# A change to a kernel

A Trainium2 kernel in Tile. Each change is traced through the code before it is run; then its result is given, and at the end why.

## The inputs

From the reference program:

~~~python
D_MODEL = 1024
BATCH = 1
SEQ = 256
DEPTH = 2
DEC_BATCH = 8
DEC_SEQ = 4
PAST_LEN = 2048
PAGE_SIZE = 128
N_MIXERS = 2
N_CONV_LAYERS = (DEPTH + 1) // 2
N_NSA_LAYERS = DEPTH // 2
D_FF = 2816
CONV_W = 3
N_HEADS = 16
HEAD_DIM = D_MODEL // N_HEADS
N_KV_HEADS = 4
GROUP = N_HEADS // N_KV_HEADS
KV_W = N_KV_HEADS * HEAD_DIM
NSA_IN = N_HEADS * HEAD_DIM + 6 * KV_W + 3 * N_HEADS
L_CMP = 32
L_SEL = 64
TOP_N = 16
WINDOW = 512
Q_CHUNK = 16
NORM_EPS = 1e-6
FORCE_BONUS = 1e4
NEG = -1e30
kernel_name = "conv_nsa_macaron_hybrid_step"
_drawn_inputs = setup_inputs
def setup_inputs(seed: int = 0) -> dict:
    key = jax.random.key(seed)
    ks = iter(jax.random.split(key, 32))
    n_pages = PAST_LEN // PAGE_SIZE
    n_used = DEC_BATCH * n_pages
    n_phys = (n_used * 5) // 4
    wb = min(WINDOW, PAST_LEN)
    def nrm(shape, scale):
        return jax.random.normal(next(ks), shape, jnp.float32) * scale
    def gain(shape):
        return 1.0 + nrm(shape, 0.02)
    page_table = jax.random.permutation(next(ks), n_phys)[:n_used].astype(jnp.int32).reshape(DEC_BATCH, n_pages)
    return {
        "x_prompt": nrm((BATCH, SEQ, D_MODEL), 1.0),
        "x_sample": nrm((DEC_BATCH, DEC_SEQ, D_MODEL), 1.0),
        "state_conv": nrm((N_CONV_LAYERS, DEC_BATCH, CONV_W - 1, D_MODEL), 1.0),
        "cache_cmp_kv": nrm((N_NSA_LAYERS, n_phys, PAGE_SIZE, 2, N_KV_HEADS, HEAD_DIM), 1.0),
        "cache_sel_kv": nrm((N_NSA_LAYERS, n_phys, PAGE_SIZE, 2, N_KV_HEADS, HEAD_DIM), 1.0),
        "cache_win_kv": nrm((N_NSA_LAYERS, DEC_BATCH, wb, 2, N_KV_HEADS, HEAD_DIM), 1.0),
        "page_table": page_table,
        "norm_ffa": gain((DEPTH, D_MODEL)),
        "w_ffa_gu": nrm((DEPTH, D_MODEL, 2 * D_FF), D_MODEL ** -0.5),
        "w_ffa_down": nrm((DEPTH, D_FF, D_MODEL), D_FF ** -0.5),
        "norm_mix": gain((DEPTH, D_MODEL)),
        "norm_ffb": gain((DEPTH, D_MODEL)),
        "w_ffb_gu": nrm((DEPTH, D_MODEL, 2 * D_FF), D_MODEL ** -0.5),
        "w_ffb_down": nrm((DEPTH, D_FF, D_MODEL), D_FF ** -0.5),
        "w_conv_in": nrm((N_CONV_LAYERS, D_MODEL, 3 * D_MODEL), D_MODEL ** -0.5),
        "w_conv": nrm((N_CONV_LAYERS, CONV_W, D_MODEL), CONV_W ** -0.5),
        "w_conv_out": nrm((N_CONV_LAYERS, D_MODEL, D_MODEL), D_MODEL ** -0.5),
        "w_nsa_in": nrm((N_NSA_LAYERS, D_MODEL, NSA_IN), D_MODEL ** -0.5),
        "pe_cmp": nrm((N_NSA_LAYERS, L_CMP, HEAD_DIM), 0.1),
        "w_cmp_k1": nrm((N_NSA_LAYERS, L_CMP, HEAD_DIM, HEAD_DIM), (L_CMP * HEAD_DIM) ** -0.5),
        "w_cmp_k2": nrm((N_NSA_LAYERS, HEAD_DIM, HEAD_DIM), HEAD_DIM ** -0.5),
        "w_cmp_v1": nrm((N_NSA_LAYERS, L_CMP, HEAD_DIM, HEAD_DIM), (L_CMP * HEAD_DIM) ** -0.5),
        "w_cmp_v2": nrm((N_NSA_LAYERS, HEAD_DIM, HEAD_DIM), HEAD_DIM ** -0.5),
        "w_nsa_out": nrm((N_NSA_LAYERS, N_HEADS * HEAD_DIM, D_MODEL), (N_HEADS * HEAD_DIM) ** -0.5),
        "norm_final": gain((D_MODEL,)),
    }
def setup_inputs(seed=0):
    import zlib
    import numpy as np
    out = dict(_drawn_inputs(seed))
    spreads = {}
    factors = {'cache_sel_kv': 2.949,
     'norm_ffa': 4.115,
     'norm_ffb': 7.029,
     'pe_cmp': 13.178,
     'norm_final': 8.112,
     'w_cmp_v1': 4.313,
     'w_cmp_v2': 3.862}
    for name, (base, spread) in spreads.items():
        noise = np.random.default_rng([zlib.crc32(name.encode()), seed]).standard_normal(out[name].shape)
        drawn = base * np.exp(spread * noise) if base else spread * noise
        out[name] = __import__('jax').numpy.asarray(drawn.astype(out[name].dtype))
    for name, factor in factors.items():
        out[name] = (out[name] * factor).astype(out[name].dtype)
    return out
~~~

## The kernel

This version passes the check below. Parts that the changes do not touch are left out, as marked.

~~~python
from contextlib import ExitStack, contextmanager
import concourse.bass as bass
import concourse.tile as tile
from concourse import mybir
from concourse._compat import with_exitstack
F32 = mybir.dt.float32
F32R = mybir.dt.float32r
I32 = mybir.dt.int32
AF = mybir.ActivationFunctionType
OP = mybir.AluOpType
AX = mybir.AxisListType
PSUM = bass.MemoryType.PSUM
P = 128
D = 1024
KD = D // P
FF = 2816
NF = FF // P
NP = 256
NB = 8
NT = 4
NS = NB * NT
N = NP + NS
KV = 4
HD = 64
PAGE = 128
NPG = 16
FILL = 0.19
EPS = 1e-6
NEG = -1e30
SCALE = HD ** -0.5
N_IN = 2608
UE = NP + 2 + NB * (NT + 2)
RAW, SPLIT, PAGES = 5, 4, 3
V_FFA, V_MIX, V_FFB, V_FIN, V_CONV, V_PE = 0, 16, 32, 48, 56, 80
class Weights:
    AHEAD = 2
    def __init__(self, nc, raw, split, bufs):
        self.nc, self.raw, self.split, self.bufs = nc, raw, split, bufs
        self.chunks, self.units = [], []
        self.loaded = self.done = self.used = 0
        self.live = 0
        self.left = {}
        self.tiles, self.parts = {}, {}
        self.stop = None
    def chunk(self, loads, nk, cols):
        self.chunks.append((loads, nk, cols))
        return len(self.chunks) - 1
    def unit(self, c, view):
        self.units.append((c, view))
        self.left[c] = self.left.get(c, 0) + 1
    def load_ahead(self):
        end = len(self.chunks) if self.stop is None else self.stop
        while self.loaded < end and self.live < self.bufs:
            loads, nk, cols = self.chunks[self.loaded]
            t = self.raw.tile([P, 2048], F32, name="raw")
            v = t[:, :nk * cols].rearrange("p (k c) -> p k c", c=cols)
            for put, src in loads:
                self.nc.sync.dma_start(put(v), src)
            self.tiles[self.loaded] = v
            self.loaded += 1
            self.live += 1
    def convert(self):
        c, view = self.units[self.done]
        v = view(self.tiles[c])
        hi, lo = [self.split.tile([P, 1024], F32R, name=n) for n in ("whi", "wlo")]
        n = 1
        for x in v.shape[1:]:
            n *= x
        parts = []
        for t in (hi, lo):
            t = t[:, :n]
            if len(v.shape) == 4:
                t = t.rearrange("p (k a c) -> p k a c", a=v.shape[2], c=v.shape[3])
            else:
                t = t.rearrange("p (k c) -> p k c", c=v.shape[2])
            parts.append(t)
        self.nc.scalar.activation(parts[0], v, AF.Copy)
        self.nc.vector.tensor_sub(parts[1], v, parts[0])
        nk = v.shape[1]
        self.parts[self.done] = [t[:, :n].rearrange("p (k c) -> p k c", k=nk) for t in (hi, lo)]
        self.done += 1
        self.left[c] -= 1
        if not self.left[c]:
            del self.tiles[c]
            self.live -= 1
            self.load_ahead()
    def ahead(self):
        self.load_ahead()
        while self.done < len(self.units) and self.done <= self.used + self.AHEAD:
            if self.units[self.done][0] not in self.tiles:
                break
            self.convert()
    def next(self):
        self.ahead()
        r = self.parts.pop(self.used)
        self.used += 1
        return r
@with_exitstack
def tile_step(ctx, tc, x_prompt, x_sample, state_conv, cache_cmp, cache_sel, cache_win, page_table,
              norm_ffa, w_ffa_gu, w_ffa_down, norm_mix, norm_ffb, w_ffb_gu, w_ffb_down,
              w_conv_in, w_conv, w_conv_out, w_nsa_in, pe_cmp, w_cmp_k1, w_cmp_k2, w_cmp_v1, w_cmp_v2,
              w_nsa_out, norm_final,
              y_prompt, y_sample, conv_p, conv_s, cmp_p, cmp_s, sel_p, sel_s, win_p, win_s):
    nc = tc.nc
    const = ctx.enter_context(tc.tile_pool(name="const", bufs=1))
    raw = ctx.enter_context(tc.tile_pool(name="raw", bufs=RAW))
    split = ctx.enter_context(tc.tile_pool(name="split", bufs=SPLIT))
    tmp = ctx.enter_context(tc.tile_pool(name="tmp", bufs=1))
    ctx.enter_context(tc.manual_schedule())
    banks = {}
    @contextmanager
    def psum_banks(**counts):
        with tc.tile_pool(name="psum", bufs=2, space=PSUM) as pool:
            banks.update(pool=pool, **counts)
            yield
    def bank(name):
        return banks["pool"].tile([P, 512], F32, name=name, bufs=banks[name])
    def mmb():
        return bank("mm")
    def trb():
        return bank("tr")
    def accb():
        return bank("acc")
    def mm(out, lhsT, rhs, start, stop):
        nc.tensor.matmul(out, lhsT, rhs, start=start, stop=stop, skip_group_check=True)
    vec = const.tile([96, P], F32, name="vec")
    xp_in = x_prompt.rearrange("b (a p) d -> p (b a) d", p=P)
    xs_in = x_sample.rearrange("b t d -> (b t) d")
    xnat = raw.tile([P, 2048], F32, name="raw")
    xv = xnat.rearrange("p (a d) -> p a d", a=2)
    xsn = raw.tile([P, 2048], F32, name="raw")
    nc.sync.dma_start(xv, xp_in)
    nc.scalar.dma_start(xsn[:NS, :D], xs_in)
    for off, ap in ((V_FFA, norm_ffa), (V_MIX, norm_mix), (V_FFB, norm_ffb), (V_CONV, w_conv[0])):
        n = ap.shape[0] * KD
        nc.scalar.dma_start(vec[off:off + n, :], ap.rearrange("l (k p) -> (l k) p", p=P))
    nc.scalar.dma_start(vec[V_FIN:V_FIN + KD, :], norm_final.rearrange("(k p) -> k p", p=P))
    nc.scalar.dma_start(vec[V_PE:V_PE + 16, :], pe_cmp[0].rearrange("(a b) d -> a (b d)", b=2))
    st_in = raw.tile([P, 2048], F32, name="raw")[:16, :D]
    nc.scalar.dma_start(st_in, state_conv[0].rearrange("b w d -> (b w) d"))
    ptb = const.tile([P, P], I32, name="ptb")
    nc.scalar.dma_start(ptb, bass.AP(tensor=page_table.tensor, offset=page_table.offset, ap=[[0, P], [1, P]]))
    mid = ctx.enter_context(tc.tile_pool(name="mid", bufs=1))
    W2 = const.tile([P, HD], F32, name="W2")
    jp = const.tile([P, P], I32, name="jp")
    nc.gpsimd.iota(jp, pattern=[[1, P]], base=0, channel_multiplier=-1)
    ident = const.tile([P, P], F32, name="ident")
    nc.vector.tensor_scalar(ident, jp, 0.0, None, op0=OP.is_equal)
    ones = const.tile([P, P], F32, name="ones")
    nc.vector.memset(ones, 1.0)
    eps = const.tile([P, 1], F32, name="eps")
    nc.vector.memset(eps, EPS)
    def tr(out, in_):
        k = in_.shape[0]
        nc.tensor.transpose(out, in_, ident[:k, :k])
    W = Weights(nc, raw, split, RAW - 1)
    def cols_of(w2d, cols):
        v = w2d.rearrange("(k p) c -> p k c", p=P)
        return [(lambda t: t, v[:, :, cols:cols + 256])]
    def half(h):
        return lambda v: v[:, :, h * P:(h + 1) * P]
    def plan_ffn(gu, down):
        for f0, f1 in HALVES:
            for f in range(f0, f1, 2):
                g = W.chunk(cols_of(gu, f * P), KD, 256)
                u = W.chunk(cols_of(gu, FF + f * P), KD, 256)
                for h in range(2):
                    W.unit(g, half(h))
                    W.unit(u, half(h))
            m = (f1 - f0) // 2
            dv = down.rearrange("(k p) c -> p k c", p=P)
            for d in range(0, KD, 2):
                cs = [W.chunk([(lambda t: t, dv[:, f0 + i * m:f0 + (i + 1) * m, d * P:d * P + 256])], m, 256)
                      for i in range(2)]
                for h in range(2):
                    for c in cs:
                        W.unit(c, half(h))
    HALVES = ((0, 12), (12, 22))
    def plan_conv():
        for d in range(0, KD, 2):
            for part in (1, 2, 0):
                c = W.chunk(cols_of(w_conv_in[0], part * D + d * P), KD, 256)
                for h in range(2):
                    W.unit(c, half(h))
        for d in range(0, KD, 2):
            c = W.chunk(cols_of(w_conv_out[0], d * P), KD, 256)
            for h in range(2):
                W.unit(c, half(h))
    plan_ffn(w_ffa_gu[0], w_ffa_down[0])
    plan_conv()
    plan_ffn(w_ffb_gu[0], w_ffb_down[0])
    plan_ffn(w_ffa_gu[1], w_ffa_down[1])
    def plan_nsa():
        v = w_nsa_in[0].rearrange("(k p) c -> p k c", p=P)
        for t in range(6):
            c = W.chunk([(lambda t: t, v[:, :, D + t * 256:D + (t + 1) * 256])], KD, 256)
            for h in range(2):
                W.unit(c, half(h))
        c = W.chunk([(lambda t: t, v[:, :, D + 6 * 256:N_IN])], KD, 48)
        W.unit(c, lambda v: v)
        for pr in range(2):
            for gp in range(2):
                loads = []
                for kp in range(2):
                    c0 = (2 * pr + kp) * 256 + gp * P
                    loads.append((lambda t, kp=kp: t[:, :, kp * P:(kp + 1) * P], v[:, :, c0:c0 + P]))
                c = W.chunk(loads, KD, 256)
                for gg in range(2):
                    W.unit(c, lambda v, gg=gg: v.rearrange("p k (kp x) -> p k kp x", kp=2)[:, :, :, gg * HD:(gg + 1) * HD])
        W.attention = len(W.chunks)
        o = w_nsa_out[0].rearrange("(pr kp g d) c -> kp d pr g c", pr=2, kp=2, d=HD)
        for d in range(0, KD, 2):
            loads = []
            for kp in range(2):
                for pr in range(2):
                    loads.append((lambda t, kp=kp, pr=pr: t[kp * HD:(kp + 1) * HD, pr * 4:(pr + 1) * 4],
                                  o[kp, :, pr, :, d * P:d * P + 256]))
            c = W.chunk(loads, KD, 256)
            for h in range(2):
                W.unit(c, half(h))
        W.stop = W.attention
    plan_nsa()
    plan_ffn(w_ffb_gu[1], w_ffb_down[1])
    xT = const.tile([P, KD, N], F32, name="xT")
    xh = const.tile([P, KD, N], F32R, name="xh")
    xl = const.tile([P, KD, N], F32R, name="xl")
    ss = const.tile([P, N], F32, name="ss")
    vecT = const.tile([P, 96], F32, name="vecT")
    sT = const.tile([P, KD, 16], F32, name="sT")
    def vectors():
        pv = trb()
        tr(pv[:, :96], vec)
        nc.vector.tensor_copy(vecT, pv[:, :96])
        ps = trb()
        for d in range(KD):
            tr(ps[:, d * 16:(d + 1) * 16], st_in[:, d * P:(d + 1) * P])
        nc.vector.tensor_copy(sT, ps[:, :KD * 16].rearrange("p (d s) -> p d s", d=KD))
    def gated(d, v):
        g = vecT[:, v + d:v + d + 1]
        nc.scalar.activation(xh[:, d], xT[:, d], AF.Copy, scale=g)
        nc.vector.scalar_tensor_tensor(xl[:, d], xT[:, d], g, xh[:, d], op0=OP.mult, op1=OP.subtract)
        sq = tmp.tile([P, N], F32, name="sq", bufs=2)
        nc.scalar.activation(sq, xT[:, d], AF.Square)
        if d == 0:
            nc.gpsimd.tensor_copy(ss, sq)
        else:
            nc.gpsimd.tensor_add(ss, ss, sq)
    def token_factor():
        p = accb()
        mm(p[:, :N], ones, ss, True, True)
        r = tmp.tile([P, N], F32, name="rms")
        nc.scalar.activation(r, p[:, :N], AF.Sqrt, scale=1.0 / D, bias=eps)
        rB = tmp.tile([P, N], F32, name="rB")
        nc.vector.reciprocal(rB, r)
        return rB
    def product(p, ah, al, k0, nk, start, stop):
        hi, lo = W.next()
        o = p[:hi.shape[2], :N]
        for k in range(nk):
            s, e = start and k == 0, stop and k == nk - 1
            mm(o, hi[:, k], ah[:, k0 + k], s, False)
            mm(o, hi[:, k], al[:, k0 + k], False, False)
            mm(o, lo[:, k], ah[:, k0 + k], False, e)
    def products2(p0, p1, ah, al, late=2, between=None):
        u = [W.next(), W.next()]
        for ks in (range(KD - late), range(KD - late, KD)):
            for p, (hi, lo) in zip((p0, p1), u):
                for k in ks:
                    mm(p[:, :N], hi[:, k], ah[:, k], k == 0, False)
                    mm(p[:, :N], hi[:, k], al[:, k], False, False)
                    mm(p[:, :N], lo[:, k], ah[:, k], False, k == KD - 1)
            if ks[0] == 0 and between:
                between()
    waiting = []
    def later(n, f):
        waiting.append([n, f])
    def tick(cost):
        due = [w for w in waiting if w[0] <= 1]
        waiting[:] = [w for w in waiting if w[0] > 1]
        for w in waiting:
            w[0] -= 1
        for _, f in due:
            f()
        fill.step(cost)
    def flush():
        while waiting:
            tick(0)
    class Fill:
        def __init__(self):
            self.gen, self.owed, self.rate = None, 0.0, 0.0
        def step(self, cost):
            self.owed += cost * self.rate
            while self.gen is not None and self.owed > 0:
                try:
                    self.owed -= next(self.gen)
                except StopIteration:
                    self.gen = None
        def drain(self):
            self.owed = 1e9
            self.step(0)
    fill = Fill()
    def pair(work, name, n):
        return (work.tile([P, n, N], F32R, name=name + "h", bufs=1), work.tile([P, n, N], F32R, name=name + "l", bufs=1))
    def ffn(work, v_next):
        Ah, Al = pair(work, "A", 12)
        rB = None
        for f0, f1 in HALVES:
            nf = f1 - f0
            for f in range(nf):
                pg, pu = mmb(), mmb()
                if f0 == 0 and f == 0:
                    products2(pg, pu, xh, xl)
                    rB = token_factor()
                else:
                    product(pg, xh, xl, 0, KD, True, True)
                    tick(3.0)
                    product(pu, xh, xl, 0, KD, True, True)
                tick(3.0)
                t1 = work.tile([P, N], F32, name="t1")
                nc.vector.tensor_mul(t1, pg[:, :N], rB)
                s1 = work.tile([P, N], F32, name="s1")
                nc.scalar.activation(s1, t1, AF.Silu)
                t2 = work.tile([P, N], F32, name="t2")
                nc.vector.tensor_mul(t2, pu[:, :N], rB)
                a = work.tile([P, N], F32, name="a")
                nc.gpsimd.tensor_mul(a, s1, t2)
                def rest(f=f, a=a):
                    nc.scalar.activation(Ah[:, f], a, AF.Copy)
                    nc.vector.tensor_sub(Al[:, f], a, Ah[:, f])
                later(1, rest)
            m = nf // 2
            for d in range(KD):
                py = mmb()
                product(py, Ah, Al, 0, m, True, False)
                tick(2.2)
                product(py, Ah, Al, m, m, False, True)
                nc.vector.scalar_tensor_tensor(xT[:, d], py[:, :N], 0.5, xT[:, d], op0=OP.mult, op1=OP.add)
                if f1 == NF:
                    gated(d, v_next)
                tick(2.2)
    def conv_mixer(work, v_next):
        Ah, Al = pair(work, "A", 12)
        ust = work.tile([P, KD, 18], F32, name="ust", bufs=1)
        rB = None
        vals = {}
        def state(d):
            ue = work.tile([P, UE], F32, name="ue")
# ... lines 348 to 350 left out
            nc.vector.tensor_copy(us[:, :, 0:2], sT[:, d].rearrange("p (b w) -> p b w", w=2))
            nc.gpsimd.tensor_mul(ue[:, 2:NP + 2], cg[:, :NP], v[:, :NP])
            nc.gpsimd.tensor_mul(us[:, :, 2:], cg[:, NP:].rearrange("p (b t) -> p b t", t=NT),
                                 v[:, NP:].rearrange("p (b t) -> p b t", t=NT))
            later(1, lambda: taps(d, ue, us))
        def taps(d, ue, us):
            nc.vector.tensor_copy(ust[:, d, 0:2], ue[:, NP:NP + 2])
            nc.vector.tensor_copy(ust[:, d, 2:].rearrange("p (b w) -> p b w", w=2), us[:, :, NT:])
            wc = [vecT[:, V_CONV + i * KD + d:V_CONV + i * KD + d + 1] for i in range(3)]
            c = work.tile([P, UE], F32, name="cv")
            n = UE - 2
            nc.scalar.activation(c[:, :n], ue[:, :n], AF.Copy, scale=wc[0])
            nc.vector.scalar_tensor_tensor(c[:, :n], ue[:, 1:n + 1], wc[1], c[:, :n], op0=OP.mult, op1=OP.add)
            nc.vector.scalar_tensor_tensor(c[:, :n], ue[:, 2:n + 2], wc[2], c[:, :n], op0=OP.mult, op1=OP.add)
            vals["c", d] = c
        def gate(d):
            bg, c = vals[0, d], vals["c", d]
            a = work.tile([P, N], F32, name="a")
            nc.gpsimd.tensor_mul(a[:, :NP], bg[:, :NP], c[:, :NP])
            nc.gpsimd.tensor_mul(a[:, NP:].rearrange("p (b t) -> p b t", t=NT),
                                 bg[:, NP:].rearrange("p (b t) -> p b t", t=NT),
                                 c[:, NP + 2:].rearrange("p (b w) -> p b w", w=NT + 2)[:, :, :NT])
            later(1, lambda: parts(d, a))
        def parts(d, a):
            nc.scalar.activation(Ah[:, d], a, AF.Copy)
            nc.vector.tensor_sub(Al[:, d], a, Ah[:, d])
        for d0 in range(0, KD, 2):
            for part in (1, 2, 0):
                ps = {d: mmb() for d in (d0, d0 + 1)}
                if d0 == 0 and part == 1:
                    products2(ps[0], ps[1], xh, xl)
                    rB = token_factor()
                for d, p in ps.items():
                    if not (d0 == 0 and part == 1):
                        product(p, xh, xl, 0, KD, True, True)
                    t = work.tile([P, N], F32, name=("t1", "t2", "s1")[part])
                    nc.vector.tensor_mul(t, p[:, :N], rB)
                    vals[part, d] = t
                    if part == 2:
                        state(d)
                    if part == 0:
                        later(1, lambda d=d: gate(d))
                    tick(3.0)
        p0, p1 = mmb(), mmb()
        tick(0)
        products2(p0, p1, Ah, Al, late=2, between=flush)
        for d in range(KD):
            if d < 2:
                p = (p0, p1)[d]
            else:
                p = mmb()
                product(p, Ah, Al, 0, KD, True, True)
            nc.vector.tensor_add(xT[:, d], p[:, :N], xT[:, d])
            gated(d, v_next)
            tick(3.0)
        so = raw.tile([P, 2048], F32, name="raw")[:18, :D]
        for hb in range(2):
            ps = trb()
            for i in range(4):
                tr(ps[:18, i * P:(i + 1) * P], ust[:, hb * 4 + i])
            nc.scalar.activation(so[:, hb * 512:(hb + 1) * 512], ps[:18], AF.Copy)
        nc.scalar.dma_start(conv_p[0, 0], so[0:2])
        nc.scalar.dma_start(conv_s[0].rearrange("b w d -> (b w) d"), so[2:18])
    def final_out(work):
        rB = token_factor()
        yo = [raw.tile([P, 2048], F32, name="raw").rearrange("p (a d) -> p a d", a=2) for _ in range(2)]
        for d in range(KD):
            y = work.tile([P, N], F32, name="t1")
            nc.vector.scalar_tensor_tensor(y, xT[:, d], vecT[:, V_FIN + d:V_FIN + d + 1], rB, op0=OP.mult, op1=OP.mult)
            ps = trb()
            tr(ps[:, 0:P], y[:, 0:P])
            tr(ps[:, P:2 * P], y[:, P:2 * P])
            tr(ps[:NS, 2 * P:3 * P], y[:, 2 * P:])
            nc.scalar.activation(yo[0][:, :, d * P:(d + 1) * P], ps[:, :2 * P].rearrange("p (a d) -> p a d", a=2), AF.Copy)
            nc.vector.tensor_copy(yo[1][:NS, 0, d * P:(d + 1) * P], ps[:NS, 2 * P:3 * P])
        nc.sync.dma_start(y_prompt[0].rearrange("(a p) d -> p a d", p=P), yo[0])
        nc.scalar.dma_start(y_sample.rearrange("b t d -> (b t) d"), yo[1][:NS, 0])
    KcT = mid.tile([P, 2, NB, 64], F32, name="KcT")
    Vc = mid.tile([P, NB, KV * HD], F32, name="Vc")
    b1 = const.tile([P, 1], F32, name="b1")
    idxc = const.tile([P, 64], I32, name="idxc")
    idxs = const.tile([P, 32], I32, name="idxs")
    rows_c = cache_cmp[0].rearrange("n (q l) c k d -> (n q) (l c k d)", l=2)
    rows_s = cache_sel[0].rearrange("n (q l) c k d -> (n q) (l c k d)", l=4)
    GELU = AF.Gelu_apprx_tanh
    def indices():
        pi = const.tile([P, 1], I32, name="pi")
        nc.gpsimd.iota(pi, pattern=[[0, 1]], base=0, channel_multiplier=1)
        for step, idx, pages in ((64, idxc, 2), (32, idxs, 4)):
            for q in range(pages):
                sl = slice(q * step, (q + 1) * step)
                off = const.tile([P, 1], F32, name=f"off{step}")
                nc.vector.tensor_scalar(off[sl], pi[sl], float(-q * step), None, op0=OP.add)
                nc.vector.tensor_scalar(idx[sl], ptb[sl, q::pages], float(step), off[sl], op0=OP.mult, op1=OP.add)
    def gelu_hidden(H, w, pool):
        Hs = pool.tile([P, P], F32, name="Hs")
        nc.scalar.activation(Hs[:, :w], H[:, :w], GELU, bias=b1)
        return Hs
    def load_w1(pool):
        w = pool.tile([P, 16, P], F32, name="W1", bufs=1)
        for c, src in enumerate((w_cmp_k1, w_cmp_v1)):
            nc.scalar.dma_start(w[:, :, c * 64:(c + 1) * 64], src[0].rearrange("(a b) d e -> (b d) a e", b=2))
        return w
    def cmp_side(cw):
        W1 = load_w1(cw)
        nc.scalar.dma_start(W2[0:64], w_cmp_k2[0])
        nc.scalar.dma_start(W2[64:], w_cmp_v2[0])
        tiles = {}
        def load(i):
            if i < 64:
                tiles[i] = cw.tile([P, 1024], F32, name="rc", bufs=3)
                nc.gpsimd.indirect_dma_start(out=tiles[i], out_offset=None, in_=rows_c,
                                             in_offset=bass.IndirectOffsetOnAxis(ap=idxc[:, i:i + 1], axis=0))
        for i in range(2):
            load(i)
        yield 3.0
        pb = accb()
        for lp in range(16):
            mm(pb[:, 0:1], W1[:, lp], vecT[:, V_PE + lp:V_PE + lp + 1], lp == 0, lp == 15)
        nc.vector.tensor_copy(b1, pb[:, 0:1])
        yield 3.4
        for b in range(NB):
            for h in range(2):
                XT = [cw.tile([P, 2048], F32, name=f"xt{c}", bufs=1) for c in range(2)]
                for j in range(4):
                    i = b * 8 + h * 4 + j
                    load(i + 2)
                    t = cw.tile([P, 1024], F32, name="rd", bufs=2)
                    nc.scalar.activation(t.rearrange("p (x l d) -> p x l d", x=8, l=2),
                                         tiles.pop(i).rearrange("p (l x d) -> p x l d", x=8, l=2), AF.Copy)
                    for c in range(2):
                        ps = trb()
                        for kv in range(KV):
                            o = (c * KV + kv) * P
                            tr(ps[:, kv * P:(kv + 1) * P], t[:, o:o + P])
                        o = XT[c].rearrange("p (l k n) -> p k n l", l=16, k=KV)[:, :, j * 8:(j + 1) * 8]
                        v = ps.rearrange("p (k n l) -> p k n l", k=KV, n=8)
                        if c == 0:
                            nc.scalar.activation(o, v, AF.Copy)
                        else:
                            nc.vector.tensor_copy(o, v)
                        yield 0.55
                H = accb()
                for lp in range(16):
                    for c in range(2):
                        mm(H[c * 64:(c + 1) * 64, :P], W1[:, lp, c * 64:(c + 1) * 64],
                           XT[c][:, lp * P:(lp + 1) * P], lp == 0, lp == 15)
                    if lp % 2:
                        yield 0.54
                Hs = gelu_hidden(H, P, cw)
                yield 0.1
                z = accb()
                for kp in range(2):
                    mm(z[kp * 64:(kp + 1) * 64, 0:64], W2[0:64],
                       Hs[0:64].rearrange("e (pr kp n) -> e kp pr n", pr=2, kp=2)[:, kp], True, True)
                hs = slice(h * 32, (h + 1) * 32)
                for kv in range(KV):
                    mm(z[hs, 64 + kv * 64:128 + kv * 64], Hs[64:, kv * 32:(kv + 1) * 32], W2[64:], True, True)
                nc.vector.tensor_copy(KcT[:, :, b, hs], z[:, 0:64].rearrange("p (a n) -> p a n", a=2))
                nc.scalar.activation(Vc[hs, b], z[hs, 64:320], AF.Copy)
                yield 0.6
    def nsa(at, v_next):
        scope = [at]
        def A(name, shape, dt=F32):
            return at.tile(shape, dt, name=name, bufs=1)
        def T(name, shape, dt=F32, bufs=1):
            return scope[-1].tile(shape, dt, name=name, bufs=bufs)
        def big(n, name):
            return split.tile([P, 1024], F32R, name=name).bitcast(F32)[:, :n]
        enter = ExitStack()
        enter.enter_context(psum_banks(mm=4, tr=2, acc=2))
        tin = enter.enter_context(tc.tile_pool(name="tin", bufs=2))
# ... lines 523 to 539 left out
        def c_rows():
            for j, (sh, m) in enumerate(((6, 1), (5, 1), (4, 1), (2, 3), (0, 3), (2, 31), (3, 15))):
                ts(rI[:, j + 1:j + 2], rI[:, 0:1], sh, m, op0=OP.logical_shift_right, op1=OP.bitwise_and)
            nc.vector.tensor_copy(rF[:, 0:8], rI)
        def c_cols():
            stt(col["kv"], col["pr"], 2.0, col["kp"], op0=OP.mult, op1=OP.add)
            stt(col["kvg"], col["kv"], 4.0, col["g"], op0=OP.mult, op1=OP.add)
            stt(col["csel"], col["b2"], 4.0, col["t"], op0=OP.mult, op1=OP.add)
            stt(col["csel"], col["g"], 8.0, col["csel"], op0=OP.mult, op1=OP.add)
            stt(col["csel"], col["pr"], 32.0, col["csel"], op0=OP.mult, op1=OP.add)
            nc.vector.tensor_copy(lin, fI)
        def c_prompt():
            ts(vmask, lin[:, :16], col["r8"], None, op0=OP.is_equal)
            ts(f2, fI, 7, None, op0=OP.bitwise_and)
            ts(rep, f2[:8], col["p"][:8], None, op0=OP.is_equal)
            ts(cm01, cmI, 0.0, None, op0=OP.is_le)
            ts(cmN, cm01, -1.0, -NEG, op0=OP.add, op1=OP.mult)
            ts(cm[:, P:], jp, 0.0, NEG, op0=OP.is_gt, op1=OP.mult)
        def c_four():
            ts(f2, fI, 2, None, op0=OP.logical_shift_right)
            nc.vector.tensor_copy(four, f2)
            ts(G, four, col["r4"], None, op0=OP.is_equal)
            ts(Sel, lin[:, :64], col["csel"], None, op0=OP.is_equal)
            ts(okvg, lin[:, :16], col["kvg"], None, op0=OP.is_equal)
            ts(okp, lin[:, :2], col["kp"], None, op0=OP.is_equal)
        def c_tokens():
            ts(f2, f2, 3, None, op0=OP.bitwise_and)
            nc.vector.tensor_copy(tk, f2)
            ts(lin, lin, 64.0, None, op0=OP.is_ge)
            stt(tk, lin, 4.0, tk, op0=OP.mult, op1=OP.add)
            for i in range(4):
                ts(pm[:NS, i:i + 1], col["p"][:NS], float(-8 * i), None, op0=OP.add)
                ts(toksel[:, i], tk[:NS], pm[:NS, i:i + 1], None, op0=OP.is_equal)
        def c_new():
            ts(f2[:, :NS], fI[:, :NS], 3, None, op0=OP.bitwise_and)
            ts(tl, f2[:, :NS], col["t"], None, op0=OP.is_le)
            for i in range(4):
                ts(pm[:, i:i + 1], col["b2"], float(2 * i), None, op0=OP.add)
                stt(nm[:, i], four[:, :NS], pm[:, i:i + 1], tl, op0=OP.is_equal, op1=OP.mult)
            ts(nm, nm, -1.0, -NEG, op0=OP.add, op1=OP.mult)
            for j in range(4):
                ts(wm[:, j, 0:1], col["t"], float(j), NEG, op0=OP.is_ge, op1=OP.mult)
# ... lines 582 to 588 left out
        R, V = {}, {}
        RS = A("RS", [P, 512])
# ... lines 591 to 594 left out
        VcP = T("VcP", [8, KV * HD])
        def rows(t, src):
            dst, dst_s, pb = outs[t]
            R[t] = T("Rk", [P, 2, 256])
# ... lines 599 to 622 left out
        XP = [T(f"XP{c}", [P, 16, KV, 8]) for c in range(2)]
# ... lines 624 to 636 left out
        def cmp_prompt():
            H = accb()
            for lp in range(16):
                for c in range(2):
                    mm(H[c * 64:(c + 1) * 64, :32], W1[:, lp, c * 64:(c + 1) * 64],
                       XP[c][:, lp].rearrange("p k n -> p (k n)"), lp == 0, lp == 15)
            Hs = gelu_hidden(H, 32, at)
            later(1, lambda: cmp_prompt2(Hs))
# ... lines 645 to 656 left out
        def cmp_prompt3():
            z = accb()
            mm(z[:, :256], rep, VcP, True, True)
            for pr in range(2):
                nc.vector.tensor_tensor(
                    VcBig[:, pr * 4:(pr + 1) * 4].rearrange("p g (a d) -> p g a d", a=2),
                    z[:, pr * P:(pr + 1) * P].rearrange("p (a d) -> p a d", a=2)[:, None].to_broadcast([P, 4, 2, HD]),
                    vmask[:, pr * 8:(pr + 1) * 8].rearrange("p (g a) -> p g a", a=2)[:, :, :, None].to_broadcast([P, 4, 2, HD]),
                    op=OP.mult)
        rB = None
# ... lines 667 to 698 left out
        def gates():
            ps = trb()
            for a in range(2):
                tr(ps[:, a * 48:(a + 1) * 48], gt[:, a * P:(a + 1) * P])
            tr(ps[:NS, 96:144], gt[:, NP:])
            nc.vector.tensor_copy(gN, ps[:, :96].rearrange("p (a c) -> p a c", a=2))
            nc.vector.tensor_copy(gS, ps[:NS, 96:144])
            later(1, gates2)
        def gates2():
            ps = trb()
            for i in range(4):
                mm(ps[:, i * 48:(i + 1) * 48], toksel[:, i], gS, True, True)
            gm = T("gm", [P, 12, 16])
            nc.vector.tensor_tensor(gm, ps[:, :192].rearrange("p (a c) -> p a c", c=16),
                                    okvg[:, None, :].to_broadcast([P, 12, 16]), op=OP.mult)
            nc.vector.tensor_reduce(grow.rearrange("p a b -> p (a b)"), gm, AX.X, OP.add)
# ... lines 715 to 728 left out
        enter.enter_context(psum_banks(mm=3, tr=3, acc=2))
        scope[-1] = enter.enter_context(tc.tile_pool(name="att", bufs=2))
        Oh, Ol = xh, xl
        K = {1: kT[2], 2: kT[4]}
# ... lines 733 to 755 left out
        def prompt_cmp2(s):
            ps = trb()
            for a in range(2):
                tr(ps[:, a * P:(a + 1) * P], s[:, a].rearrange("p h n -> p (h n)"))
            nc.vector.tensor_copy(PcT, ps[:, :NP])
# ... lines 761 to 793 left out
        def prompt_turn(u):
            S1, S0, mx, sm = units[u]
            PA = big(4 * NP, ("wlo", "whi")[u % 2]).rearrange("p (j k) -> p j k", j=4)
            PB = T("PB", [P, 4, P])
# ... lines 798 to 807 left out
        def prompt_values(u):
            pr, g = divmod(u, 4)
            PA, PB = units.pop(u)
# ... lines 811 to 823 left out
        def load_pages():
            while len(pages) + len(done) < len(order):
# ... lines 826 to 831 left out
                t = raw.tile([P, 2048], F32, name="raw") if ring == "raw" else T("page", [P, 2048], F32, PAGES)
# ... lines 833 to 841 left out
        def groups():
            return [(b2 * 2 + pr, b2, pr) for b2 in range(2) for pr in range(2)]
# ... lines 844 to 860 left out
        def s_imp(i):
            M, L, nb, Og, s = stats[i]
            rc = T("rc", [P, 1], F32, 2)
            nc.vector.reciprocal(rc, L[:, 0:1])
            pc = T("pcs", [P, 64])
            ts(pc, s[:, 0:64], rc, None, op0=OP.mult)
            masks[i] = pc
# ... lines 868 to 882 left out
        def s_mask(i):
            rk = T("rk", [P, 30])
            nc.vector.tensor_reduce(rk, masks[i], AX.X, OP.add)
            mk = T("mk", [P, 32, 16], F32, 2)
            nc.gpsimd.memset(mk[:, 0:32:31], 0.0)
            ts(mk[:, 1:31], rk[:, :, None].to_broadcast([P, 30, 16]), 12.5, NEG, op0=OP.is_ge, op1=OP.mult)
            masks[i] = mk
# ... lines 890 to 906 left out
        def s_scores(c):
# ... lines 908 to 915 left out
            S = T("S", [P, 4, P], F32, 2)
# ... lines 917 to 924 left out
        def s_turn_p(c):
            pt = trb()
            S = SS.pop(c)
            for s in range(4):
                tr(pt[:, s * P:(s + 1) * P], S[:, s])
            PTs[c] = T("PTs", [P, 4, P], F32, 2)
            nc.vector.tensor_copy(PTs[c], pt.rearrange("p (s r) -> p s r", s=4))
# ... lines 932 to 972 left out
        def s_final2(i):
            s, a = stats[i]
            pt = trb()
            tr(pt[:, :P], s)
            PTm = T("PTm", [P, P], F32, 2)
            nc.vector.tensor_copy(PTm, pt[:, :P])
            stats[i] = (PTm, a)
        def s_final3(i):
            PTm, a = stats[i]
            o = accb()
            for q, b2, pr in groups():
                mm(o[q * 32:(q + 1) * 32, :P], PTm[:, q * 32:(q + 1) * 32], Vc[:, 2 * i + b2, pr * P:(pr + 1) * P], True, True)
            nc.vector.tensor_add(a, o[:, :P], a)
            av = a.rearrange("p (k d) -> p k d", k=2)
            nc.vector.tensor_tensor(av, av, okp[:, :, None].to_broadcast([P, 2, HD]), op=OP.mult)
        def s_out(i):
            a = stats.pop(i)[1]
            o = accb()
            mm(o[:, :64], a, Sel, True, True)
            v = o[:, :64].rearrange("p (u x) -> p u x", u=KD)
            cs = slice(NP + 8 * i, NP + 8 * (i + 1))
            nc.scalar.activation(Oh[:, :, cs], v, AF.Copy)
            nc.vector.tensor_sub(Ol[:, :, cs], v, Oh[:, :, cs])
# ... lines 996 to 1005 left out
        def hook(r, f, *a):
            at_round.setdefault(r, []).append((f, a))
# ... lines 1008 to 1019 left out
        NC = len(chunks)
        def item():
            if prompt:
                prompt.pop(0)()
        load_pages()
        nc.scalar.activation(Vc[64:], RS[64:, None, 256:].to_broadcast([64, NB, 256]), AF.Copy)
        s_small(0)
        s = prompt_cmp()
# ... lines 1028 to 1037 left out
        for c in range(NC + 3):
# ... lines 1039 to 1053 left out
            if c < NC:
                s_values(c)
        while prompt:
            item()
        W.stop = None
        enter.close()
        enter.enter_context(psum_banks(mm=4, tr=2, acc=2))
        p0, p1 = mmb(), mmb()
        products2(p0, p1, Oh, Ol)
        for d in range(KD):
            if d < 2:
                p = (p0, p1)[d]
            else:
                p = mmb()
                product(p, Oh, Ol, 0, KD, True, True)
            nc.vector.tensor_add(xT[:, d], p[:, :N], xT[:, d])
            tick(3.0)
        for d in range(KD):
            gated(d, v_next)
        enter.close()
    with psum_banks(mm=4, tr=2, acc=2), tc.tile_pool(name="ffn0", bufs=2) as work:
        vectors()
        for d in range(KD):
            ps = mmb()
            tr(ps[:, 0:P], xv[:, 0, d * P:(d + 1) * P])
            tr(ps[:, P:2 * P], xv[:, 1, d * P:(d + 1) * P])
            tr(ps[:, 2 * P:N], xsn[:NS, d * P:(d + 1) * P])
            nc.vector.tensor_copy(xT[:, d], ps[:, :N])
            gated(d, V_FFA)
        indices()
        fill.gen = cmp_side(work)
        fill.rate = FILL
        ffn(work, V_MIX)
        conv_mixer(work, V_FFB)
        ffn(work, V_FFA + KD)
        ffn(work, V_MIX + KD)
        fill.drain()
    with tc.tile_pool(name="nsa", bufs=2) as at:
        nsa(at, V_FFB + KD)
    with psum_banks(mm=4, tr=2, acc=2), tc.tile_pool(name="ffn1", bufs=2) as work:
        ffn(work, V_FIN)
        final_out(work)
_INS = ["x_prompt", "x_sample", "state_conv", "cache_cmp_kv", "cache_sel_kv", "cache_win_kv", "page_table",
        "norm_ffa", "w_ffa_gu", "w_ffa_down", "norm_mix", "norm_ffb", "w_ffb_gu", "w_ffb_down",
        "w_conv_in", "w_conv", "w_conv_out", "w_nsa_in", "pe_cmp", "w_cmp_k1", "w_cmp_k2", "w_cmp_v1",
        "w_cmp_v2", "w_nsa_out", "norm_final"]
_OUTS = [(1, 256, 1024), (8, 4, 1024), (1, 1, 2, 1024), (1, 8, 2, 1024),
         (1, 1, 256, 2, 4, 64), (1, 8, 4, 2, 4, 64), (1, 1, 256, 2, 4, 64), (1, 8, 4, 2, 4, 64),
         (1, 1, 256, 2, 4, 64), (1, 8, 512, 2, 4, 64)]
def kernel(**inputs):
    import numpy as np
    import concourse.bacc as bacc
    from concourse.bass_utils import run_bass_kernel_spmd
    nc = bacc.Bacc("TRN2", target_bir_lowering=False, num_devices=1)
    arrays, args = {}, []
    for name in _INS:
        a = np.ascontiguousarray(inputs[name])
        arrays[f"in_{name}_dram"] = a
        args.append(nc.dram_tensor(f"in_{name}_dram", a.shape, mybir.dt.from_np(a.dtype), kind="ExternalInput").ap())
    for i, shape in enumerate(_OUTS):
        args.append(nc.dram_tensor(f"out_{i}_dram", shape, F32, kind="ExternalOutput").ap())
    with tile.TileContext(nc) as tc:
        tile_step(tc, *args)
    r = run_bass_kernel_spmd(nc, [arrays], core_ids=[0])
    return tuple(r.results[0][f"out_{i}_dram"] for i in range(len(_OUTS)))
~~~

## The check

Each version is built for the chip and then run in the instruction-level simulator with its race detector on. The run must end, and the outputs must be finite and agree with the reference within bounds. A version can fail by a data race, a semaphore race, a deadlock, NaN or inf, wrong values, a read of memory that it has not written, or a refusal by the build. The simulator fills memory that was never written with NaN and refuses most reads of bytes that still belong to an earlier tile. Tile gives a tile its slot at its first write; tiles of one tag take their slots in the order in which the code first writes them, while other ready work may be reordered; a deadlock over slots is found when the kernel is built. The race detector takes semaphore waits and drains, with what follows from them, as order. Queue order serves between TensorE's matmuls and transposes, except in the row-tile case below; on another engine it does not order a compute instruction's write after an earlier compute instruction's read, whatever the distance. It also counts as data races, when nothing orders them, two engines on one PSUM bank and 32-partition quadrant, reads included; two matmuls from different row tiles of one tiling mode into one bank and quadrant; and two Pool instructions in which different Q7 cores both read or both write the same 16 partitions, the cores being counted from each operand's start partition. A wait on an engine's compute instruction covers its earlier compute instructions. Most reads of SBUF or PSUM bytes last written under another tensor's name are refused, padding included.

## Change 1, to the kernel above

~~~diff
--- before.py
+++ after.py
@@ -24,14 +24,14 @@
 HD = 64
 PAGE = 128
 NPG = 16
-FILL = 0.19
+FILL = 0.235
 EPS = 1e-6
 NEG = -1e30
 SCALE = HD ** -0.5
 N_IN = 2608
 UE = NP + 2 + NB * (NT + 2)
 RAW, SPLIT, PAGES = 5, 4, 3
-V_FFA, V_MIX, V_FFB, V_FIN, V_CONV, V_PE = 0, 16, 32, 48, 56, 80
+V_FFA, V_PE, V_MIX, V_FFB, V_FIN, V_CONV = 0, 16, 32, 48, 64, 72
 class Weights:
     AHEAD = 2
     def __init__(self, nc, raw, split, bufs):
@@ -48,9 +48,9 @@
     def unit(self, c, view):
         self.units.append((c, view))
         self.left[c] = self.left.get(c, 0) + 1
-    def load_ahead(self):
+    def load_ahead(self, most=99):
         end = len(self.chunks) if self.stop is None else self.stop
-        while self.loaded < end and self.live < self.bufs:
+        while self.loaded < end and self.live < min(self.bufs, most):
             loads, nk, cols = self.chunks[self.loaded]
             t = self.raw.tile([P, 2048], F32, name="raw")
             v = t[:, :nk * cols].rearrange("p (k c) -> p k c", c=cols)
@@ -123,25 +123,28 @@
         return bank("acc")
     def mm(out, lhsT, rhs, start, stop):
         nc.tensor.matmul(out, lhsT, rhs, start=start, stop=stop, skip_group_check=True)
+    mid = ctx.enter_context(tc.tile_pool(name="mid", bufs=1))
     vec = const.tile([96, P], F32, name="vec")
-    xp_in = x_prompt.rearrange("b (a p) d -> p (b a) d", p=P)
-    xs_in = x_sample.rearrange("b t d -> (b t) d")
     xnat = raw.tile([P, 2048], F32, name="raw")
     xv = xnat.rearrange("p (a d) -> p a d", a=2)
     xsn = raw.tile([P, 2048], F32, name="raw")
-    nc.sync.dma_start(xv, xp_in)
-    nc.scalar.dma_start(xsn[:NS, :D], xs_in)
-    for off, ap in ((V_FFA, norm_ffa), (V_MIX, norm_mix), (V_FFB, norm_ffb), (V_CONV, w_conv[0])):
+    st_in = raw.tile([P, 2048], F32, name="raw")[:16, :D]
+    ptb = const.tile([P, P], I32, name="ptb")
+    W2 = const.tile([P, HD], F32, name="W2")
+    def load_vec(queue, off, ap):
         n = ap.shape[0] * KD
-        nc.scalar.dma_start(vec[off:off + n, :], ap.rearrange("l (k p) -> (l k) p", p=P))
-    nc.scalar.dma_start(vec[V_FIN:V_FIN + KD, :], norm_final.rearrange("(k p) -> k p", p=P))
-    nc.scalar.dma_start(vec[V_PE:V_PE + 16, :], pe_cmp[0].rearrange("(a b) d -> a (b d)", b=2))
-    st_in = raw.tile([P, 2048], F32, name="raw")[:16, :D]
-    nc.scalar.dma_start(st_in, state_conv[0].rearrange("b w d -> (b w) d"))
-    ptb = const.tile([P, P], I32, name="ptb")
-    nc.scalar.dma_start(ptb, bass.AP(tensor=page_table.tensor, offset=page_table.offset, ap=[[0, P], [1, P]]))
-    mid = ctx.enter_context(tc.tile_pool(name="mid", bufs=1))
-    W2 = const.tile([P, HD], F32, name="W2")
+        queue.dma_start(vec[off:off + n, :], ap.rearrange("l (k p) -> (l k) p", p=P))
+    load_vec(nc.scalar, V_FFA, norm_ffa)
+    nc.sync.dma_start(xv, x_prompt.rearrange("b (a p) d -> p (b a) d", p=P))
+    nc.scalar.dma_start(xsn[:NS, :D], x_sample.rearrange("b t d -> (b t) d"))
+    def load_rest():
+        q = nc.gpsimd
+        for off, ap in ((V_MIX, norm_mix), (V_FFB, norm_ffb), (V_CONV, w_conv[0])):
+            load_vec(q, off, ap)
+        q.dma_start(vec[V_FIN:V_FIN + KD, :], norm_final.rearrange("(k p) -> k p", p=P))
+        q.dma_start(vec[V_PE:V_PE + 16, :], pe_cmp[0].rearrange("(a b) d -> a (b d)", b=2))
+        q.dma_start(st_in, state_conv[0].rearrange("b w d -> (b w) d"))
+        q.dma_start(ptb, bass.AP(tensor=page_table.tensor, offset=page_table.offset, ap=[[0, P], [1, P]]))
     jp = const.tile([P, P], I32, name="jp")
     nc.gpsimd.iota(jp, pattern=[[1, P]], base=0, channel_multiplier=-1)
     ident = const.tile([P, P], F32, name="ident")
@@ -154,17 +157,20 @@
         k = in_.shape[0]
         nc.tensor.transpose(out, in_, ident[:k, :k])
     W = Weights(nc, raw, split, RAW - 1)
-    def cols_of(w2d, cols):
+    def cols_of(w2d, cols, w=256):
         v = w2d.rearrange("(k p) c -> p k c", p=P)
-        return [(lambda t: t, v[:, :, cols:cols + 256])]
+        return [(lambda t: t, v[:, :, cols:cols + w])]
     def half(h):
         return lambda v: v[:, :, h * P:(h + 1) * P]
-    def plan_ffn(gu, down):
+    def plan_ffn(gu, down, first=False):
         for f0, f1 in HALVES:
-            for f in range(f0, f1, 2):
-                g = W.chunk(cols_of(gu, f * P), KD, 256)
-                u = W.chunk(cols_of(gu, FF + f * P), KD, 256)
-                for h in range(2):
+            cuts = list(range(f0, f1, 2)) + [f1]
+            if first and not f0:
+                cuts = [f0] + list(range(f0 + 1, f1, 2)) + [f1]
+            for f, e in zip(cuts, cuts[1:]):
+                g = W.chunk(cols_of(gu, f * P, (e - f) * P), KD, (e - f) * P)
+                u = W.chunk(cols_of(gu, FF + f * P, (e - f) * P), KD, (e - f) * P)
+                for h in range(e - f):
                     W.unit(g, half(h))
                     W.unit(u, half(h))
             m = (f1 - f0) // 2
@@ -186,7 +192,7 @@
             c = W.chunk(cols_of(w_conv_out[0], d * P), KD, 256)
             for h in range(2):
                 W.unit(c, half(h))
-    plan_ffn(w_ffa_gu[0], w_ffa_down[0])
+    plan_ffn(w_ffa_gu[0], w_ffa_down[0], first=True)
     plan_conv()
     plan_ffn(w_ffb_gu[0], w_ffb_down[0])
     plan_ffn(w_ffa_gu[1], w_ffa_down[1])
@@ -227,24 +233,30 @@
     ss = const.tile([P, N], F32, name="ss")
     vecT = const.tile([P, 96], F32, name="vecT")
     sT = const.tile([P, KD, 16], F32, name="sT")
-    def vectors():
+    def vectors(r0, r1):
         pv = trb()
-        tr(pv[:, :96], vec)
-        nc.vector.tensor_copy(vecT, pv[:, :96])
+        tr(pv[:, :r1], vec[:r1])
+        nc.vector.tensor_copy(vecT[:, r0:r1], pv[:, r0:r1])
+    def states():
         ps = trb()
         for d in range(KD):
             tr(ps[:, d * 16:(d + 1) * 16], st_in[:, d * P:(d + 1) * P])
         nc.vector.tensor_copy(sT, ps[:, :KD * 16].rearrange("p (d s) -> p d s", d=KD))
-    def gated(d, v):
-        g = vecT[:, v + d:v + d + 1]
-        nc.scalar.activation(xh[:, d], xT[:, d], AF.Copy, scale=g)
-        nc.vector.scalar_tensor_tensor(xl[:, d], xT[:, d], g, xh[:, d], op0=OP.mult, op1=OP.subtract)
+    def gated_hi(d, v):
+        nc.scalar.activation(xh[:, d], xT[:, d], AF.Copy, scale=vecT[:, v + d:v + d + 1])
+    def gated_lo(d, v):
+        nc.vector.scalar_tensor_tensor(xl[:, d], xT[:, d], vecT[:, v + d:v + d + 1], xh[:, d], op0=OP.mult, op1=OP.subtract)
+    def squares(d):
         sq = tmp.tile([P, N], F32, name="sq", bufs=2)
         nc.scalar.activation(sq, xT[:, d], AF.Square)
         if d == 0:
             nc.gpsimd.tensor_copy(ss, sq)
         else:
             nc.gpsimd.tensor_add(ss, ss, sq)
+    def gated(d, v):
+        gated_hi(d, v)
+        gated_lo(d, v)
+        squares(d)
     def token_factor():
         p = accb()
         mm(p[:, :N], ones, ss, True, True)
@@ -301,7 +313,7 @@
     fill = Fill()
     def pair(work, name, n):
         return (work.tile([P, n, N], F32R, name=name + "h", bufs=1), work.tile([P, n, N], F32R, name=name + "l", bufs=1))
-    def ffn(work, v_next):
+    def ffn(work, after):
         Ah, Al = pair(work, "A", 12)
         rB = None
         for f0, f1 in HALVES:
@@ -336,7 +348,7 @@
                 product(py, Ah, Al, m, m, False, True)
                 nc.vector.scalar_tensor_tensor(xT[:, d], py[:, :N], 0.5, xT[:, d], op0=OP.mult, op1=OP.add)
                 if f1 == NF:
-                    gated(d, v_next)
+                    after(d)
                 tick(2.2)
     def conv_mixer(work, v_next):
         Ah, Al = pair(work, "A", 12)
@@ -411,20 +423,43 @@
             nc.scalar.activation(so[:, hb * 512:(hb + 1) * 512], ps[:18], AF.Copy)
         nc.scalar.dma_start(conv_p[0, 0], so[0:2])
         nc.scalar.dma_start(conv_s[0].rearrange("b w d -> (b w) d"), so[2:18])
+    fin = {}
+    def last(work, d):
+        y = work.tile([P, N], F32, name="t1")
+        nc.scalar.activation(y, xT[:, d], AF.Copy, scale=vecT[:, V_FIN + d:V_FIN + d + 1])
+        squares(d)
+        h, i = divmod(d, 4)
+        if i == 0:
+            fin[h] = [trb(), trb(), accb()]
+        for a in range(3):
+            tr(fin[h][a][:min(P, N - a * P), i * P:(i + 1) * P], y[:, a * P:min(N, (a + 1) * P)])
+        if d == 0:
+            fin["y"] = [work.tile([P, a, D], F32, name=f"y{a}", bufs=1) for a in (2, 1)]
+        if d == 3:
+            Y, Z = fin["y"]
+            nc.scalar.activation(Y[:, 0, :512], fin[0][0], AF.Copy)
+            nc.vector.tensor_copy(Y[:, 1, :512], fin[0][1])
+            nc.vector.tensor_copy(Z[:NS, 0, :512], fin[0][2][:NS])
     def final_out(work):
-        rB = token_factor()
-        yo = [raw.tile([P, 2048], F32, name="raw").rearrange("p (a d) -> p a d", a=2) for _ in range(2)]
-        for d in range(KD):
-            y = work.tile([P, N], F32, name="t1")
-            nc.vector.scalar_tensor_tensor(y, xT[:, d], vecT[:, V_FIN + d:V_FIN + d + 1], rB, op0=OP.mult, op1=OP.mult)
-            ps = trb()
-            tr(ps[:, 0:P], y[:, 0:P])
-            tr(ps[:, P:2 * P], y[:, P:2 * P])
-            tr(ps[:NS, 2 * P:3 * P], y[:, 2 * P:])
-            nc.scalar.activation(yo[0][:, :, d * P:(d + 1) * P], ps[:, :2 * P].rearrange("p (a d) -> p a d", a=2), AF.Copy)
-            nc.vector.tensor_copy(yo[1][:NS, 0, d * P:(d + 1) * P], ps[:NS, 2 * P:3 * P])
-        nc.sync.dma_start(y_prompt[0].rearrange("(a p) d -> p a d", p=P), yo[0])
-        nc.scalar.dma_start(y_sample.rearrange("b t d -> (b t) d"), yo[1][:NS, 0])
+        Y, Z = fin["y"]
+        p = accb()
+        for a in range(3):
+            m = min(P, N - a * P)
+            mm(p[:m, a:a + 1], ss[:, a * P:a * P + m], ones[:, 0:1], True, True)
+        r = tmp.tile([P, 4], F32, name="rn")
+        for rows, cs in ((slice(0, P), slice(0, 2)), (slice(0, NS), slice(2, 3))):
+            nc.scalar.activation(r[rows, cs], p[rows, cs], AF.Sqrt, scale=1.0 / D, bias=eps[rows])
+            nc.vector.reciprocal(r[rows, cs], r[rows, cs])
+        nc.scalar.activation(Y[:, 0, 512:], fin[1][0], AF.Copy, scale=r[:, 0:1])
+        nc.vector.tensor_scalar(Y[:, 0, :512], Y[:, 0, :512], r[:, 0:1], None, op0=OP.mult)
+        yv = y_prompt[0].rearrange("(a p) d -> p a d", p=P)
+        nc.sync.dma_start(yv[:, 0], Y[:, 0])
+        nc.vector.tensor_scalar(Y[:, 1, 512:], fin[1][1], r[:, 1:2], None, op0=OP.mult)
+        nc.scalar.activation(Y[:, 1, :512], Y[:, 1, :512], AF.Copy, scale=r[:, 1:2])
+        nc.sync.dma_start(yv[:, 1], Y[:, 1])
+        nc.scalar.activation(Z[:NS, 0, 512:], fin[1][2][:NS], AF.Copy, scale=r[:NS, 2:3])
+        nc.vector.tensor_scalar(Z[:NS, 0, :512], Z[:NS, 0, :512], r[:NS, 2:3], None, op0=OP.mult)
+        nc.scalar.dma_start(y_sample.rearrange("b t d -> (b t) d"), Z[:NS, 0])
     KcT = mid.tile([P, 2, NB, 64], F32, name="KcT")
     Vc = mid.tile([P, NB, KV * HD], F32, name="Vc")
     b1 = const.tile([P, 1], F32, name="b1")
@@ -452,6 +487,11 @@
             nc.scalar.dma_start(w[:, :, c * 64:(c + 1) * 64], src[0].rearrange("(a b) d e -> (b d) a e", b=2))
         return w
     def cmp_side(cw):
+        yield 3.0
+        vectors(V_PE, 96)
+        states()
+        indices()
+        yield 3.0
         W1 = load_w1(cw)
         nc.scalar.dma_start(W2[0:64], w_cmp_k2[0])
         nc.scalar.dma_start(W2[64:], w_cmp_v2[0])
@@ -1071,27 +1111,37 @@
         for d in range(KD):
             gated(d, v_next)
         enter.close()
+    def to(v):
+        return lambda d: gated(d, v)
     with psum_banks(mm=4, tr=2, acc=2), tc.tile_pool(name="ffn0", bufs=2) as work:
-        vectors()
+        W.load_ahead(3)
+        vectors(0, V_PE)
+        for d in range(KD + 1):
+            if d < KD:
+                ps = mmb()
+                tr(ps[:, 0:P], xv[:, 0, d * P:(d + 1) * P])
+                tr(ps[:, P:2 * P], xv[:, 1, d * P:(d + 1) * P])
+                tr(ps[:, 2 * P:N], xsn[:NS, d * P:(d + 1) * P])
+                nc.vector.tensor_copy(xT[:, d], ps[:, :N])
+                gated_hi(d, V_FFA)
+            if d:
+                gated_lo(d - 1, V_FFA)
+            if d in (2, 5):
+                W.convert()
         for d in range(KD):
-            ps = mmb()
-            tr(ps[:, 0:P], xv[:, 0, d * P:(d + 1) * P])
-            tr(ps[:, P:2 * P], xv[:, 1, d * P:(d + 1) * P])
-            tr(ps[:, 2 * P:N], xsn[:NS, d * P:(d + 1) * P])
-            nc.vector.tensor_copy(xT[:, d], ps[:, :N])
-            gated(d, V_FFA)
-        indices()
+            squares(d)
+        load_rest()
         fill.gen = cmp_side(work)
         fill.rate = FILL
-        ffn(work, V_MIX)
+        ffn(work, to(V_MIX))
         conv_mixer(work, V_FFB)
-        ffn(work, V_FFA + KD)
-        ffn(work, V_MIX + KD)
+        ffn(work, to(V_FFA + KD))
+        ffn(work, to(V_MIX + KD))
         fill.drain()
     with tc.tile_pool(name="nsa", bufs=2) as at:
         nsa(at, V_FFB + KD)
     with psum_banks(mm=4, tr=2, acc=2), tc.tile_pool(name="ffn1", bufs=2) as work:
-        ffn(work, V_FIN)
+        ffn(work, lambda d: last(work, d))
         final_out(work)
 _INS = ["x_prompt", "x_sample", "state_conv", "cache_cmp_kv", "cache_sel_kv", "cache_win_kv", "page_table",
         "norm_ffa", "w_ffa_gu", "w_ffa_down", "norm_mix", "norm_ffb", "w_ffb_gu", "w_ffb_down",
~~~

### Trace

1. The diff, in order.
- `FILL` goes 0.19 → 0.235; the `V_*` offsets in `vec`/`vecT` are permuted.
- `load_ahead(most=99)` caps live chunks on tag `raw` (5 slots).
- `mid` opens earlier. The loads of `xnat`, `xsn` and `norm_ffa` stay early; those of the other vectors, `st_in` and `ptb` move into `load_rest` on the gpsimd queue.
- `cols_of(w)` and `plan_ffn(first)` cut the first chunks to 128 columns.
- `vectors(r0, r1)`, `states()`, `gated_hi`, `gated_lo` and `squares` are split out; `ffn` takes a callback.
- `last` and a new `final_out` use `tr`/`acc` banks, tags `y2`, `y1`, `t1` and `rn`.
- `cmp_side` now calls `vectors(V_PE, 96)`, `states()` and `indices()`.
- The prologue interleaves `W.convert()` with the transposes.

2. Offsets. FFA 0–15, PE 16–31, MIX 32–47, FFB 48–63, FIN 64–71, CONV 72–95: that is 16+16+16+16+8+24 = 96 rows, with no overlap. `load_vec` writes `ap.shape[0] * KD` rows: 16 for the two-layer norms and 24 for `w_conv[0]`. The PE source has 16 rows of 128. All uses are symbolic in the printed lines.

3. First vector read. `tr(pv[:, :r1], vec[:r1])` with r1=16 takes a [16,128] input and `ident[:16,:16]`, giving [128,16]. Only rows 0–15 are read, and `load_vec(nc.scalar, V_FFA, norm_ffa)` wrote those. The second call reads rows 0–95, of which `load_rest` wrote 16–95, and copies columns 16–95. Both copies start at partition 0.

4. Can a reader of `vecT[:, 16:]` or `sT` come before its writer in code? The first `ffn` tick adds 3.0·0.235 = 0.705, so the generator stops at the first `yield 3.0`, owed −2.295. Four more ticks of 0.705 make it +0.525, which runs `vectors(V_PE, 96)`, `states()` and `indices()`. These ticks are at f=1 and f=2. The first reader of V_MIX is `after(d)` when `f1 == NF`, much later; `sT` and V_CONV are read in `conv_mixer`, later still. The gathers and the `pb` matmuls follow in the same generator. The order is right.

5. Weight plan. For f0=0: cuts = [0] + [1,3,5,7,9,11] + [12], so widths are 1,2,2,2,2,2,1, total 12. The trip (0,1) gives g,u; the trip (1,3) gives g,u,g,u; the last (11,12) gives g,u from column 11·128. The consumer takes g then u for each f, so the order agrees. A 128-wide chunk has nk·cols = 1024 and `half(0)` covers it. The second half stays range(12,22,2)+[22], five pairs.

6. Raw slots, the delicate part. First writes: xnat, xsn, then `W.load_ahead(3)` writes c0, c1, c2: five slots full. At d=2 `W.convert()` finishes c0's only unit; live goes 3→2 and `load_ahead()` loads c3 and c4. c3 takes c0's slot. Does c4 wait for something that waits for it? It needs c1, xnat or xsn released. c1 is released by the convert at d=5, whose data is already ahead of c4 on sync. The xnat and xsn releases need the transposes through d=7, which need only `mmb` evacuations by Vector. None of these needs c4.

7. At d=5 c1 is released, live 4→3, and c5 is loaded behind c4; it can take xnat's or xsn's slot after the transposes. Then `st_in` has its first write in `load_rest`: chunks c2–c5 hold four slots and `st_in` the fifth. Its release is the eight transposes in `states()`, about five ticks later; until then the weights keep to four slots and recycle among themselves. The sync queue carries only weight loads here, so a blocked load holds back no Vector or TensorE work. Work on the other engines may proceed while a slot is awaited, and the releases needed here do not depend on the blocked load, so the wait is finite.

8. Split slots. Units 0 and 1 are converted early. The first `next()` converts unit 2 (`done <= used + 2`), the second converts unit 3: four live with SPLIT=4. Unit 4 comes after `products2` has emitted the readers of 0 and 1. The same high-water mark as without the early converts.

9. Prologue values. `gated_hi(d)` writes `xh[:, d]` before `gated_lo(d - 1)` reads its own column; at d=8 the last low part is made. `squares(0)` starts `ss` and seven adds follow, before `token_factor`. These Pool operands all start at partition 0, so each core keeps its own 16 partitions.

10. The gpsimd DMAs have equal dtypes and no transpose. The Trainium skill's DMA page allows plain copies from GpSimd. `ptb` repeats only its source, not its destination. Vector's port lock can delay descriptors, which costs time only.

11. `last`, banks. tr=2, acc=2. d=0 takes both `tr` banks and one `acc`; `token_factor`'s bank was released long before. Transposes with i=0..3 fill columns 0–511 for 128, 128 and 32 rows. At d=3 all three are copied to `Y` and `Z[:NS]`. d=4 takes new tiles, of which the two `tr` ones wait for copies already emitted. `p = accb()` in `final_out` needs the bank of `fin[0][2]`, released at d=3, while `fin[1][2]` holds the other. `fill.gen` is None after the drain, so nothing else competes. No circular wait here.

12. `final_out` arithmetic. For a=0,1,2, `ss[:, a*P:a*P+m]` as lhsT against `ones[:, 0:1]` gives m sums in column a, m = 128, 128, 32. A later `start` clears bits, not data, as the Trainium skill's PSUM page says, and nothing accumulates afterwards. `Sqrt(sum/D + eps)` is inverted by Vector. Columns 0:2 are valid on 128 rows and column 2 on 32; the reads are `r[:, 0:1]`, `r[:, 1:2]`, `r[:NS, 2:3]`. Tokens are now on partitions, so a per-row factor on gained, transposed x is the reference normalisation.

13. Operands. ACT and Vector each read one PSUM tensor and write fp32 to SBUF; the scales are [P,1] in SBUF. At d=3 and at the end the two engines read different banks, or the same tile in tracked order. In-place scaling of `Y[:, 0, :512]` is over identical ranges. Output DMAs follow both halves of each row.

14. Space. `y2` + `y1` add 8 + 4 = 12 KiB in `ffn1`. `ffn0`, with the same `ffn` tags, additionally holds W1 8, xt 16, rc 12, rd 8 KiB, and `mid` and `const` are unchanged, so `ffn1` stays below a pool that fits. The old two `raw` tiles are no longer taken there.

15. `FILL` 0.235 only moves generator steps. H may be live over a `token_factor`; one `acc` bank is then free, and z is allocated only after `gelu_hidden` is emitted. `fill.drain()` still completes KcT and the first 64 partitions of Vc before `nsa`. Partly omitted bodies, `state` and `conv_mixer` among them, are not in question here.

16. Weighing. No fault was found. The riskiest new access is the write of c4 into tag `raw` while xnat and xsn still have readers to come; the `W.convert()` at d=5 and the transposes, none of which depends on c4, close it. The residual doubt is the builder's handling of that slot wait under the manual schedule. The forecast is a pass.

Verdict before the run: it passes the check (chance of passing: 85 in 100).

### Result

The version passed the check.

## Why change 1 passed

A near version deadlocked:

~~~text
DeadlockException: Deadlock detected!
Tile raw_15858 (needed by I-16009, InstTensorCopy from kernel.py::442) is waiting for a slot of tag 'raw' (without tag= or offset=, a tile's tag is its name) of pool 'raw' (bufs=5); all of that tag's slots are held by raw_15805, raw_15828, raw_15857, raw_15912, raw_15933.
If the tiles on a line above must be live at the same time, raise bufs= for their tag or give some of them another tag.
  line 1165, in kernel: with tile.TileContext(nc) as tc:
~~~

From that version to this one:

~~~diff
--- before.py
+++ after.py
@@ -435,5 +435,5 @@
             tr(fin[h][a][:min(P, N - a * P), i * P:(i + 1) * P], y[:, a * P:min(N, (a + 1) * P)])
         if d == 0:
-            fin["y"] = [raw.tile([P, 2048], F32, name="raw").rearrange("p (a d) -> p a d", a=2) for _ in range(2)]
+            fin["y"] = [work.tile([P, a, D], F32, name=f"y{a}", bufs=1) for a in (2, 1)]
         if d == 3:
             Y, Z = fin["y"]
~~~

The easiest place to break was the staging of the final output. `last` first writes `Y` and `Z` at d=3, while down-projection weights are still queued.

In the near version both were `raw` tiles, a tag with 5 slots. The last down half has 8 chunks of two units each. After the products of d=3, 8 units are used and 10 converted, so chunks 4 to 7 are all live: `W` holds its full 4 slots. `Y` takes the fifth.

`Z` then needs a sixth. The message shows `raw_15858` wanted by an `InstTensorCopy`, likely `nc.vector.tensor_copy(Z[:NS, 0, :512], fin[0][2][:NS])`. Its neighbour `raw_15857`, likely `Y`, is among the five holders. The next chunk to free needs unit 10, whose `tensor_sub` the code emits on Vector only at d=4, behind that copy. That closes the cycle.

The line `fin["y"] = [work.tile([P, a, D], F32, name=f"y{a}", bufs=1) for a in (2, 1)]` gives `y2` and `y1` a slot each, which no weight holds. The message and the code's counts decide this.

On a chip. No chip run of this version is shown, and a pass in the simulator leaves that open.

The trace in hindsight. The forecast was right. Step 14 comes nearest to the deciding fact: "The old two `raw` tiles are no longer taken there". It treats this only as space, and step 11 checks the wait circle over PSUM banks, not over the slots of `Y` and `Z`. The trace therefore never counts 4 weight chunks plus two output tiles against 5 slots.

Steps 6 and 7 do make that kind of count for the prologue, and it recounts correctly, as do the split slots in step 8 and the 0.705 ticks in step 4. The pass settles the doubt left in step 16 about the slot wait of c4. No step rests on left-out lines.

To carry over. When a change writes staging tiles while a prefetcher still runs, add its full live count to the new tiles for that tag. Then check whether the release it needs is issued behind the waiting write on the same engine.
